# A change to a kernel

A Trainium2 kernel in raw Bass. Each change is traced through the code before it is run; then its result is given, and at the end why.

## The inputs

From the reference program:

~~~python
D_MODEL = 1024
BATCH = 1
SEQ = 512
DEPTH = 2
CHUNK = 64
N_MIXERS = 2
EPS = 1e-6
A_HEADS = 16
A_KV_HEADS = 4
A_GROUP = A_HEADS // A_KV_HEADS
A_HEAD_DIM = 64
A_WINDOW = 128
A_WIN_CHUNKS = A_WINDOW // CHUNK
A_BAND = A_WIN_CHUNKS * CHUNK
A_QKV_DIM = (A_HEADS + 2 * A_KV_HEADS) * A_HEAD_DIM
REL_BUCKETS = 32
REL_MAX_DIST = 128
B_HEADS = 4
B_KEY_DIM = D_MODEL // 2
B_VAL_DIM = D_MODEL
B_HK = B_KEY_DIM // B_HEADS
B_HV = B_VAL_DIM // B_HEADS
B_GATE_RANK = 16
B_GATE_NORM = 16.0
B_IN_DIM = 2 * B_KEY_DIM + 2 * B_VAL_DIM + B_GATE_RANK
D_FF = 2816
CONV_W = 3
N_A_LAYERS = (DEPTH + 1) // 2
N_B_LAYERS = DEPTH // 2
NEG = -1e30
kernel_name = "hybrid_swa_sink_gla_convffn"
_drawn_inputs = setup_inputs
def setup_inputs(seed: int = 0) -> dict:
    key = jax.random.key(seed)
    ks = jax.random.split(key, 20)
    f32 = jnp.float32
    nrm = lambda k, shape, scale: jax.random.normal(k, shape, f32) * scale
    return {
        "x": nrm(ks[0], (BATCH, SEQ, D_MODEL), 1.0),
        "mix_norm": 1.0 + nrm(ks[1], (DEPTH, D_MODEL), 0.05),
        "ffn_norm": 1.0 + nrm(ks[2], (DEPTH, D_MODEL), 0.05),
        "final_norm": 1.0 + nrm(ks[3], (D_MODEL,), 0.05),
        "rel_bias": nrm(ks[4], (REL_BUCKETS, A_HEADS), 0.5),
        "a_w_qkv": nrm(ks[5], (N_A_LAYERS, D_MODEL, A_QKV_DIM), D_MODEL ** -0.5),
        "a_sinks": nrm(ks[6], (N_A_LAYERS, A_HEADS), 0.5),
        "a_w_o": nrm(ks[7], (N_A_LAYERS, A_HEADS * A_HEAD_DIM, D_MODEL), (A_HEADS * A_HEAD_DIM) ** -0.5),
        "b_w_in": nrm(ks[8], (N_B_LAYERS, D_MODEL, B_IN_DIM), D_MODEL ** -0.5),
        "b_w_gate": nrm(ks[9], (N_B_LAYERS, B_GATE_RANK, B_KEY_DIM), B_GATE_RANK ** -0.5),
        "b_gate_bias": nrm(ks[10], (N_B_LAYERS, B_KEY_DIM), 0.1),
        "b_norm": 1.0 + nrm(ks[11], (N_B_LAYERS, B_HV), 0.05),
        "b_w_o": nrm(ks[12], (N_B_LAYERS, B_VAL_DIM, D_MODEL), B_VAL_DIM ** -0.5),
        "f_w_up": nrm(ks[13], (DEPTH, D_MODEL, 2 * D_FF), D_MODEL ** -0.5),
        "f_conv_w": nrm(ks[14], (DEPTH, CONV_W, D_FF), CONV_W ** -0.5),
        "f_conv_b": nrm(ks[15], (DEPTH, D_FF), 0.02),
        "f_w_down": nrm(ks[16], (DEPTH, D_FF, D_MODEL), D_FF ** -0.5),
    }
def setup_inputs(seed=0):
    import zlib
    import numpy as np
    out = dict(_drawn_inputs(seed))
    spreads = {}
    factors = {'a_sinks': 8.0, 'f_conv_b': 3.413}
    for name, (base, spread) in spreads.items():
        noise = np.random.default_rng([zlib.crc32(name.encode()), seed]).standard_normal(out[name].shape)
        drawn = base * np.exp(spread * noise) if base else spread * noise
        out[name] = __import__('jax').numpy.asarray(drawn.astype(out[name].dtype))
    for name, factor in factors.items():
        out[name] = (out[name] * factor).astype(out[name].dtype)
    return out
~~~

## The kernel

This version passes the check below. Parts that the changes do not touch are left out, as marked.

~~~python
from contextlib import ExitStack
import numpy as np
import concourse.bass as bass
from concourse import mybir
F32, F32R, U32 = mybir.dt.float32, mybir.dt.float32r, mybir.dt.uint32
ALU, ACT, AX = mybir.AluOpType, mybir.ActivationFunctionType, mybir.AxisListType
P = 128
T = 512
D = 1024
KT_D = D // P
FF = 2816
FT = FF // P
CHUNK = 64
# ... lines 14 to 16 left out
A_HEADS, KV, HD = 16, 4, 64
A_SCALE = HD ** -0.5
BH, HK, HV = 4, 128, 256
B_SCALE = HK ** -0.5
RANK = 16
LO = 32
GATE_NORM = 16.0
REL = 2 * P - 64
SLOTS = 4
TH = T // 2
# ... lines 27 to 32 stand in the diff
UP0 = 20
B_V, B_Q, B_K, B_G, B_O = 64, 72, 76, 80, 88
UP1 = 96
UP = (UP0, UP1)
F0, PAIRS = (0, 12), (6, 5)
AL_COUNT = (0, 2 * PAIRS[0] + 1)
AL_LAYER = 2 * (PAIRS[0] + PAIRS[1]) + 2
PRODUCTS = ("Z1", "W11", "W12", "Z2", "Z4", "Z3", "W22")
ROUNDS = ((("Z1", 0), ("W11", 0), ("W12", 0), ("Z2", 0), ("Z4", 0), ("Z3", 0)),
# ... lines 42 to 49 left out
B4, B5, B6, B7 = 4, 5, 6, 7
SETS = ((4, 5, 6), (7, 0, 1))
def trunk(nc, xT, gains, w_qkv, sinks, rel_bias, w_o, w_bin, w_ga, w_gate, b_norm, w_bo, w_up, conv_w, conv_b,
          w_down0, w_down1, onehot, ident, causal, causal_pair, out, bias_rows):
    with ExitStack() as ctx:
# ... lines 55 to 63 left out
        def sem(name):
            return ctx.enter_context(nc.semaphore(name))
        place_at[0] += (PHASE - place_at[0]) % ROW
        XH = place("XH", [P, KT_D, T], F32R)
        XL = place("XL", [P, KT_D, T], F32R)
        weights_at = place_at[0]
        KIB = 1024
        WH, WL, WRAW = [], [], []
        for slot, at in enumerate((42, 50, 0, 8)):
            at = weights_at + at * KIB
            WH.append(place(f"WH{slot}", [P, D], F32R, at=at))
            WL.append(place(f"WL{slot}", [P, D], F32R, at=at + 4 * KIB))
            WRAW.append(place(f"WRAW{slot}", [P, D], at=at + 4 * KIB))
# ... lines 77 to 96 left out
        STD = place("STD", [P, T])
# ... lines 98 to 151 left out
        TB = place("TB", [P, REL])
        HOT = place("HOT", [P, REL])
        RB = place("RB", [P, A_HEADS])
# ... lines 155 to 158 left out
        fifth_raw_a = place("FIFTH_RAW_A", [P, D], at=spare_at)
        fifth_lo_a = place("FIFTH_LO_A", [P, D], F32R, at=spare_at)
        fifth_hi_a = place("FIFTH_HI_A", [P, D], F32R, at=spare_at + 4 * D)
# ... lines 162 to 179 left out
        KUT = place("KUT", [P, 4, P])
        assert place_at[0] <= weights_at + 32 * KIB
        assert place_at[0] <= weights_at + 42 * KIB and max(end_a, end_b) <= end_ffn
        fifth_raw_b = nc.alloc_sbuf_tensor_at("FIFTH_RAW_B", [P, D], F32, offset=vtt_at)
        fifth_lo_b = nc.alloc_sbuf_tensor_at("FIFTH_LO_B", [P, D], F32R, offset=vtt_at)
        fifth_hi_b = nc.alloc_sbuf_tensor_at("FIFTH_HI_B", [P, D], F32R, offset=vtt_at + 4 * D)
        fifth = {A_O + 4: (fifth_raw_a, fifth_hi_a, fifth_lo_a), B_O + 4: (fifth_raw_b, fifth_hi_b, fifth_lo_b)}
        PS = ctx.enter_context(nc.psum_tensor("PS", [P, 8, T], F32))
        raw_landed = [sem(f"raw_landed{s}") for s in range(SLOTS)]
# ... lines 189 to 195 stand in the diff
        small_set = sem("small_set")
        xh_ready, xl_ready = sem("xh_ready"), sem("xl_ready")
        sq_ready, ss_ready = sem("sq_ready"), sem("ss_ready")
        ssh_ready, ssl_ready, onesr_ready = sem("ssh_ready"), sem("ssl_ready"), sem("onesr_ready")
        gah_ready, wgr_ready = sem("gah_ready"), sem("wgr_ready")
        ms_done, std_ready, r_ready = sem("ms_done"), sem("std_ready"), sem("r_ready")
        tb_done, tb_ready, rows_out, bias_in = sem("tb_done"), sem("tb_ready"), sem("rows_out"), sem("bias_in")
        bias_ready, k_dup = sem("bias_ready"), sem("k_dup")
# ... lines 204 to 250 left out
        def _(sp):
            def load(u, src):
                if u >= SLOTS:
                    sp.wait_ge(unit_done, u - SLOTS + 1)
                sp.dma_start(WRAW[u % SLOTS][:], src).then_inc(raw_landed[u % SLOTS], 16)
            def load_fifth(u, src):
                sp.wait_ge(hi_ready, u - SLOTS + 1)
                sp.dma_start(fifth[u][0][:], src).then_inc(raw_landed[0], 16)
            def load_all(u0, src, first, n):
                with sp.Fori(first, n - SLOTS + 1, SLOTS) as i:
                    for s in range(SLOTS):
                        sp.wait_ge(unit_done, i + (u0 + s - SLOTS + 1))
                        sp.dma_start(WRAW[s][:], src[bass.ds(i + s, 1)].rearrange("a p c -> p (a c)"))\
                          .then_inc(raw_landed[s], 16)
            def load_down(n, name):
                sp.dma_start(DRAW[name][:, 0:down_cols(n)], quarter(n, name)).then_inc(plain[name], 16)
            def load_21(n, name):
                sp.dma_start(with_sum(n, name)[:, 0:down_cols(n)], quarter(n, "W21"))\
                    .then_inc(first_half[name, n % 4], 16)
            def load_up(layer, chunk):
                u0, n = UP[layer], 4 * (2 * layer + chunk)
                first, last = 2 * F0[chunk], 2 * (F0[chunk] + 2 * PAIRS[chunk])
                load_all(u0, w_up[layer], first + (SLOTS if chunk else 0), last - SLOTS)
# ... lines 274 to 277 left out
                for j in range(last - SLOTS, last):
                    load(u0 + j, w_up[layer, j])
                for r in (1, 2):
                    sp.wait_ge(unit_done, u0 + last - SLOTS + r)
                    load_21(n + r, "Z1")
                    load_21(n + r, "Z3")
                sp.wait_ge(conv_ready, FT * layer + F0[chunk] + 2 * PAIRS[chunk])
                load_21(n + 3, "Z1")
                sp.wait_ge(unit_done, u0 + last)
                load_down(n, "W22")
            def load_round(n, src, next_unit):
                r = n % 4
                if r:
                    sp.wait_ge(down_done, COUNT[n - 1, "W22"])
                    load_down(n, "W22")
                if r < 3:
                    sp.wait_ge(down_done, COUNT[n, "W11"])
                    load_down(n + 1, "W11")
                    sp.wait_ge(down_done, COUNT[n, "W12"])
                    load_down(n + 1, "W12")
                if r == 0:
                    layer, chunk = n // 8, n // 4 % 2
                    sp.wait_ge(al_ready, AL_LAYER * layer + AL_COUNT[chunk] + 2 * PAIRS[chunk] + 1)
                    load_21(n + 3, "Z3")
                if src is not None and r == 2:
                    sp.wait_ge(down_lo["Z3"], n)
                    load(next_unit, src[0])
                    sp.wait_ge(down_lo["Z3"], n + 1)
                    load(next_unit + 1, src[1])
            def load_chunk(n0, src=None, next_unit=0):
                for n in range(n0, n0 + 4):
                    load_round(n, src, next_unit)
                if src is not None:
                    sp.wait_ge(down_done, COUNT[n0 + 3, "Z3"])
# ... lines 312 to 325 stand in the diff
            load_fifth(A_O + 4, w_o[4])
            for u in range(A_O + 5, UP0):
                load(u, w_o[u - A_O])
            load_up(0, 0)
            load_chunk(0, w_up[0, 2 * F0[1]:], UP0 + 2 * F0[1])
            load_up(0, 1)
            load_chunk(4, w_bin, B_V)
            load_all(B_V, w_bin, SLOTS, 24)
            for u in range(B_O, B_O + 4):
                load(u, w_bo[u - B_O])
            sp.wait_ge(vtt_done, 8)
            sp.wait_ge(kd_ready, 4)
            sp.wait_ge(ku_ready, 4)
# ... lines 339 to 346 left out
            for half, pieces in enumerate((((0, 3), (3, 5)), ((0, 1), (1, 3), (3, 5)))):
                tokens = slice(half * TH, (half + 1) * TH)
                for m0, m1 in pieces:
                    sp.wait_ge(fin_ready, DVE_TILES * half + m1)
                    sp.dma_start(out[:, m0:m1, tokens], X[:, m0:m1, tokens]).then_inc(out_written, 16)
                sp.wait_ge(pool_fin, (KT_D - DVE_TILES) * (half + 1))
                sp.dma_start(out[:, DVE_TILES:, tokens], X[:, DVE_TILES:, tokens]).then_inc(out_written, 16)
                sp.wait_ge(fin_ready, DVE_TILES * (half + 1))
                sp.dma_start(out[:, DVE_TILES - 1, tokens], X[:, DVE_TILES - 1, tokens]).then_inc(out_written, 16)
                stores += len(pieces) + 2
            sp.wait_ge(out_written, 16 * stores)
        @block.tensor
        def _(pe):
            mm = nc.tensor.matmul
            def product(s, bank, hi, lo, kbs, wkb, start=True, stop=True, part_ready=None, wh=None, wl=None):
                wh, wl = wh or WH[s], wl or WL[s]
                last = None
                for n, kb in enumerate(kbs):
                    if part_ready is not None:
                        pe.wait_ge(part_ready[0], part_ready[1] + kb + 1)
                    c = (wkb + n) * P
                    for w, x in ((wh, hi), (wh, lo), (wl, hi)):
                        last = mm(PS[:, bank], w[:, c:c + P], x[:, kb],
                                  start=start and n == 0 and w is wh and x is hi,
                                  stop=stop and n == len(kbs) - 1 and w is wl)
                return last
            def unit(u, s, hi, lo, bank=None, banks=4, evacuated=None, **kw):
                pe.wait_ge(lo_ready, u + 1)
                if evacuated is not None:
                    pe.wait_ge(*evacuated)
                elif not isinstance(u, int) or u >= 4:
                    pe.wait_ge(unit_evac, u - banks + 1)
                product(s, s if bank is None else bank, hi, lo, range(KT_D), 0, **kw).then_inc(unit_done, 1)
            def mean_square(st):
                if st == 0:
                    pe.wait_ge(ss_ready, KT_D)
                    mm(PS[:, B4], ONES, SS[:], start=True, stop=True).then_inc(ms_done, 1)
                    return
                pe.wait_ge(ssl_ready, st)
                mm(PS[:, B4], ONESR[:], SSH[:], start=True, stop=False)
                mm(PS[:, B4], ONESR[:], SSL[:], start=False, stop=True).then_inc(ms_done, 1)
# ... lines 388 to 392 left out
            def up_phase(layer, st, chunk):
                u0 = UP[layer] + 2 * F0[chunk]
                for j in range(SLOTS):
                    if chunk == 0:
                        unit(u0 + j, j, XH, XL, part_ready=(xl_ready, KT_D * st))
                    else:
# ... lines 399 to 401 left out
                        unit(u0 + j, j, XH, XL)
# ... lines 403 to 405 left out
                with pe.Fori(1, PAIRS[chunk], 1) as i:
                    unit(4 * i + u0, 0, XH, XL)
                    unit(4 * i + (u0 + 1), 1, XH, XL, evacuated=(value_ready, 2 * i + (gated - 1)))
                    unit(4 * i + (u0 + 2), 2, XH, XL)
                    unit(4 * i + (u0 + 3), 3, XH, XL, evacuated=(value_ready, 2 * i + gated))
            def down_product(n, name, bank, start, ready=None):
                pe.wait_ge(down_lo[name], n + 1)
                x = BLOCK[name]
                for kb in range(PAIRS[n // 4 % 2]):
                    if ready is not None:
                        pe.wait_ge(al_ready, ready(kb))
                    c = slice(kb * P, (kb + 1) * P)
                    for w, act_part in ((DH[name], AH), (DH[name], AL), (DL[name], AH)):
                        last = mm(PS[:, bank, 0:TH], w[:, c], act_part[:, kb, x],
# ... lines 420 to 423 left out
            def z1(n, ready=None):
                if n % 4 == 0:
                    pe.wait_ge(unit_done, chunk_end(n))
# ... lines 427 to 453 left out
            def down_phase(layer, chunk):
# ... lines 455 to 466 left out
                    w12(m)
                    z2(m)
                    z4(m)
                    z3(m)
                w11(n + 3)
                w22(n + 2)
                z1(n + 3)
                z2(n + 3)
# ... lines 475 to 494 stand in the diff
            pe.wait_ge(tb_ready, 1)
            pe.wait_ge(std_ready, 1)
            for bank, half, first in V_TILES:
                for f in range(2):
                    c = half * 2 * P + f * P
                    last = nc.tensor.transpose(PS[:, bank, c:c + P], VT[:, f, first:first + P], IDENT[:])
            last.then_inc(vt_done, 1)
            unit(5, 1, XH, XL)
            def scores(k):
# ... lines 504 to 512 left out
                for j in range(2):
                    for half in range(2):
                        q, keys = QT[:, g % 2, 2 * p + j], KT[:, g, half]
                        c = (2 * j + half) * P
                        first = max(2 * p - 1 + j, 0) * CHUNK
                        last = mm(PS[:, B4 + k % 2, c:c + P], q, keys[:, first:first + P], start=True, stop=True)
# ... lines 519 to 526 left out
            def values(k):
# ... lines 528 to 531 left out
                for j in range(2):
                    for half in range(2):
                        last = mm(PS[64 * half:64 * half + 64, B7, j * P:(j + 1) * P],
# ... lines 535 to 537 left out
            def out_part(u, kbs, hi, lo, start, stop):
                return product(u % 4, u % 4, hi, lo, kbs, kbs[0], start=start, stop=stop)
            for k in range(16):
                g, p = divmod(k, 4)
                if g < 3:
                    u = A_Q + 2 + k // 2
                    if k % 2 == 0:
                        pe.wait_ge(lo_ready, u + 1)
                        pe.wait_ge(unit_evac, u - 3)
                    last = out_part(u, range(4 * (k % 2), 4 * (k % 2) + 4), XH, XL, k % 2 == 0, k % 2 == 1)
                    if k % 2 == 1:
                        last.then_inc(unit_done, 1)
                else:
                    u = A_O + p
                    pe.wait_ge(lo_ready, u + 1)
# ... lines 553 to 561 left out
            out_part(A_O, range(4, 6), OH, OL, False, False)
            turn_probs(14)
            values(13)
            out_part(A_O + 1, range(4, 6), OH, OL, False, False)
            turn_probs(15)
            values(14)
            out_part(A_O + 2, range(4, 6), OH, OL, False, False)
            values(15)
            out_part(A_O + 3, range(4, 6), OH, OL, False, False)
            pe.wait_ge(ol_ready, 16)
            for u in range(A_O, A_O + 4):
                out_part(u, range(6, 8), OH, OL, False, True).then_inc(unit_done, 1)
            unit(A_O + 4, 0, OH, OL, wh=fifth[A_O + 4][1], wl=fifth[A_O + 4][2])
            for u in range(A_O + 5, A_O + 8):
                unit(u, u % 4, OH, OL)
# ... lines 577 to 583 left out
            for kb in range(KT_D):
                pe.wait_ge(xl_ready, 2 * KT_D + kb + 1)
                for x in (XH, XL):
                    last = mm(PS[:, B5], GA[:, kb], x[:, kb], start=kb == 0 and x is XH,
                              stop=kb == KT_D - 1 and x is XL)
            last.then_inc(ga_done, 1)
            def gate_logits(t):
# ... lines 591 to 595 left out
                mm(PS[:, B6 + t % 2], GAT[:, t * P:(t + 1) * P], WGR[:], start=True, stop=True).then_inc(z_done, 1)
            def cumulate(h):
# ... lines 598 to 600 left out
                for t in range(4):
                    last = mm(PS[:, B6 + h % 2, t * P:(t + 1) * P], GK[:, t, h * HK:(h + 1) * HK], CAUSAL[:],
# ... lines 603 to 616 left out
            for j in range(16):
                after_down(7, j)
                unit(B_V + j, j % 4, XH, XL)
# ... lines 620 to 629 left out
            def head_scores(h):
# ... lines 631 to 636 left out
                for p in range(4):
                    c = slice(p * P, (p + 1) * P)
                    mm(PS[:, B4, c], EN[:, h, c], EP[:, h, c], start=True, stop=True)
                    first, second = slice(p * P, p * P + CHUNK), slice(p * P + CHUNK, (p + 1) * P)
# ... lines 641 to 670 left out
            def head_square(h):
# ... lines 672 to 674 left out
                mm(PS[:, B4], ONES, SQ[:, 0], start=True, stop=True).then_inc(hms_done, 1)
            for h in range(BH):
# ... lines 677 to 684 left out
                pe.wait_ge(lo_ready, u + 2)
# ... lines 686 to 688 left out
                product((u + 1) % 4, 1, XH, XL, range(4, 8), 4, start=False).then_inc(unit_done, 1)
                outputs(h)
            for u in range(B_O, B_O + 4):
                pe.wait_ge(lo_ready, u + 1)
# ... lines 693 to 702 left out
            for u in range(B_O, B_O + 4):
                pe.wait_ge(yl_ready, 8)
                out_part(u, range(6, 8), YH, YL, False, True).then_inc(unit_done, 1)
# ... lines 706 to 736 left out
        def _(act):
            A = nc.scalar.activation
            def unit_hi(u, s, landed):
                act.wait_ge(raw_landed[s], landed)
                nc.scalar.copy(WH[s][:], WRAW[s][:]).then_inc(hi_ready, 1)
            def hi_unit(u):
                if u in fifth:
                    act.wait_ge(raw_landed[0], 16 * (u // 4) + 16)
                    nc.scalar.copy(fifth[u][1][:], fifth[u][0][:]).then_inc(hi_ready, 1)
                else:
                    unit_hi(u, u % 4, 16 * (u // 4) + 16)
            def after_wait(m):
                return slice(m, m + 1) if isinstance(m, int) else bass.ds(act.snap(m), 1)
            def x_hi(st, m):
                A(XH[:, m:m + 1, :], X[:, m:m + 1, :], ACT.Copy, scale=GAIN[:, st, m:m + 1]).then_inc(xh_ready, 1)
            def x_square(st, m):
                if KT_D * st + m >= 2:
                    act.wait_ge(ss_ready, m + (KT_D * st - 1))
                A(SQ[:, m % 2], X[:, m], ACT.Square).then_inc(sq_ready, 1)
            def x_tile(st, m, m_even=None):
# ... lines 757 to 760 left out
                if st < 4:
                    A(XH[:, tile, :], X[:, tile, :], ACT.Copy, scale=GAIN[:, st, tile]).then_inc(xh_ready, 1)
                A(SQ[:, par:par + 1, :], X[:, tile, :], ACT.Square).then_inc(sq_ready, 1)
            def std(st):
                if st:
                    act.wait_ge(ss_ready, KT_D * (st + 1))
                    nc.scalar.copy(SSH[:], SS[:]).then_inc(ssh_ready, 1)
                act.wait_ge(ms_done, st + 1)
                A(STD[:], PS[:, B4], ACT.Sqrt, bias=EPSC[:], scale=1.0 / D).then_inc(std_ready, 1)
# ... lines 770 to 777 left out
            def even_hi(layer, m, kb):
                act.wait_ge(t_ready, FT * layer + m + 1)
                pair = after_wait(kb)
                nc.scalar.copy(AH[:, pair, 0:2].rearrange("p o b t -> p (o b) t"), RW[:, 1:3]).then_inc(ah_ready, 1)
            def odd_hi(layer, m, kb):
                act.wait_ge(t_ready, FT * layer + m + 1)
                pair = after_wait(kb)
                nc.scalar.copy(AH[:, pair, 2:7].rearrange("p o b t -> p (o b) t"), RW[:, 3:8]).then_inc(ah_ready, 1)
            def weight_hi(n, name):
# ... lines 787 to 792 left out
                if name == "Z3" and n % 4 == 0:
                    act.wait_ge(unit_done, chunk_end(n))
                elif name == "Z3" or name == "Z1" and n % 4:
                    act.wait_ge(down_done, COUNT[n - 1, name])
                c = slice(0, down_cols(n))
                raw = with_sum(n, name) if name in ("Z1", "Z3") else DRAW[name]
                nc.scalar.copy(DH[name][:, c], raw[:, c]).then_inc(down_hi[name], 1)
            def up_steps(layer, chunk):
# ... lines 801 to 807 left out
                hi_unit(u0 + 3)
                gate_conv(layer, f0, 0)
                gate_silu(layer, f0, 0)
                hi_unit(u0 + 4)
# ... lines 812 to 821 left out
                hi_unit(u0 + 4 * pairs - 1)
# ... lines 823 to 833 left out
                nc.scalar.copy(AH[:, kb, 2:4], RW[:, 3:5]).then_inc(ah_ready, 1)
                act.wait_ge(nt2_ready, (FT * layer + f) // 2 + 1)
                act.wait_ge(t1_ready, (FT * layer + f) // 2 + 1)
                nc.scalar.copy(AH[:, kb, 4:6], RW[:, 5:7]).then_inc(ah_ready, 1)
                act.wait_ge(t_ready, FT * layer + f + 2)
                nc.scalar.copy(AH[:, kb, 6], RW[:, 7]).then_inc(ah_last, 1)
            def down_round(n, st, next_unit):
# ... lines 841 to 857 left out
                elif next_unit is not None:
                    hi_unit(next_unit)
                    hi_unit(next_unit + 1)
            def ffn(layer, st):
                u0, n = UP[layer], 8 * layer
                for j in range(2):
                    act.wait_ge(unit_evac, u0 - 1 + j)
                    x_tile(st, 6 + j)
                    if j == 0:
                        hi_unit(u0 + 2)
# ... lines 868 to 870 left out
                    down_round(n + r, None, u0 + 2 * F0[1])
                hi_unit(u0 + 2 * F0[1] + 2)
                up_steps(layer, 1)
                for r in range(4):
                    down_round(n + 4 + r, st + 1, None if layer else B_V)
                if layer == 0:
                    act.wait_ge(x_taken, COUNT[7, "W12"])
                    x_tile(st + 1, 6)
# ... lines 879 to 918 stand in the diff
                             (SINK[:], sinks), (CONVW[:], conv_w),
                             (CONVB[:], conv_b), (BNORM[:], b_norm), (WG[0:RANK, :], w_gate[0:RANK]),
                             (WG[RANK:RANK + 1, :], w_gate[RANK:RANK + 1]),
                             (WG[LO:LO + RANK, :], w_gate[0:RANK]), (WG[2 * LO:2 * LO + RANK, :], w_gate[0:RANK]),
                             (WG[3 * LO:3 * LO + RANK, :], w_gate[0:RANK]),
                             (WG[3 * LO + RANK:3 * LO + RANK + 1, :], w_gate[RANK:RANK + 1]), (GARAW[:], w_ga)):
                act.dma_start(dst, src).then_inc(consts, 16)
            act.wait_ge(rows_out, 16)
            for hh in range(2):
                for half in range(2):
                    rows = slice(64 * hh, 64 * hh + 64)
                    act.dma_start(BIAS[rows, :, 2 + half],
                                  bass.AP(tensor=bias_rows.tensor,
                                          offset=bias_rows.offset + (2 * hh + half) * 64 * REL + 63,
                                          ap=[[REL - 1, 64], [4 * 64 * REL, KV], [1, P]])).then_inc(bias_in, 16)
            for g in range(KV):
                if g % 2 == 0:
                    act.wait_ge(unit_evac, g // 2 + 1)
                here, there = slice(64 * (g % 2), 64 * (g % 2) + 64), slice(64 - 64 * (g % 2), 128 - 64 * (g % 2))
                act.dma_start(KT[there, g, 1 - g % 2], KT[here, g, g % 2]).then_inc(k_dup, 16)
            hi_unit(6)
            act.wait_ge(vt_done, 1)
            for bank, tiles in ((B5, V[:, 0, 0:2]), (B6, V[:, 0, 2:4]), (B7, V[:, 1, 1:3]), (B4, V[:, 1, 3:4])):
                n = 2 if bank != B4 else 1
                nc.scalar.copy(tiles, PS[:, bank, 0:2 * P * n].rearrange("p (t f) -> p t f", t=n)).then_inc(v_copied, 1)
            hi_unit(7)
# ... lines 945 to 952 left out
            def probs_copy(k):
# ... lines 954 to 956 left out
                nc.scalar.copy(PT[:, k % 2], PS[:, B6].rearrange("p (i c) -> p i c", i=4)).then_inc(pt_ready, 1)
            def o_view(k):
                return PS[:, B7, 0:2 * P].rearrange("p (j a q) -> p a j q", j=2, a=2)
# ... lines 960 to 962 left out
            def o_hi(k):
                act.wait_ge(pv_done, k + 1)
                nc.scalar.copy(o_tiles(OH, k), o_view(k)).then_inc(oh_ready, 1)
            for k in range(16):
# ... lines 967 to 972 left out
                if k % 2 == 0 and k <= 8:
                    hi_unit(8 + k // 2)
                elif 9 <= k <= 12 and k != 10:
                    hi_unit(k + 3 if k > 9 else 13)
                elif k == 14:
                    hi_unit(A_O + 4)
# ... lines 979 to 982 left out
            for m in range(6):
                act.wait_ge(unit_evac, A_O + m + 1)
                x_tile(1, m)
                if m >= 1:
                    hi_unit(A_O + 4 + m)
            ffn(0, 1)
            std(2)
            def decays(h):
                act.wait_ge(cum_done, h + 1)
                nc.scalar.copy(EU[:, h], PS[:, B6 + h % 2]).then_inc(c_copied, 1)
# ... lines 993 to 997 left out
            def values_copy(j):
                act.wait_ge(vtt_done, j + 1)
                nc.scalar.copy(VV[:, :, j * P:(j + 1) * P], PS[:, B4 + j % 2].rearrange("p (t f) -> p t f", t=4))\
# ... lines 1001 to 1011 left out
            for j in range(16):
                hi_unit(B_V + j + 3)
# ... lines 1014 to 1020 left out
            def head_keys(h):
                act.wait_ge(kut_done, h + 1)
                nc.scalar.copy(KUT[:], PS[:, B5].rearrange("p (i c) -> p i c", i=4)).then_inc(kut_ready, 1)
            def head_outputs(h):
                for vt, o in ((0, EN), (1, EU)):
                    act.wait_ge(o_done, 2 * h + vt + 1)
                    nc.scalar.copy(o[:, h], PS[:, 2 + vt]).then_inc(act_step, 1)
# ... lines 1028 to 1030 left out
            def head_std(h):
# ... lines 1032 to 1034 left out
                A(STD[:], PS[:, B4], ACT.Sqrt, bias=EPSC[:], scale=1.0 / HV).then_inc(hstd_ready, 1)
# ... lines 1036 to 1038 left out
            def head_hi(h):
                for vt in range(2):
                    act.wait_ge(y_ready, 2 * h + vt + 1)
                    nc.scalar.copy(YH[:, 2 * h + vt], (EN if vt == 0 else EU)[:, h]).then_inc(yh_ready, 1)
            for h in range(BH):
                u = B_G + 2 * h
                hi_unit(u + 3)
# ... lines 1046 to 1051 left out
                hi_unit(u + 4)
# ... lines 1053 to 1066 left out
            for half in range(2):
# ... lines 1068 to 1076 left out
                A(RMS[:, 2 * half:2 * half + 2], PS[:, END_BANKS[half][0], 0:2], ACT.Sqrt, bias=EPSC[:],
                  scale=1.0 / D).then_inc(std_ready, 1)
        @block.vector
        def _(dve):
            tt, stt, ts = nc.vector.tensor_tensor, nc.vector.scalar_tensor_tensor, nc.vector.tensor_scalar
# ... lines 1082 to 1086 left out
            def lo(u, s):
                dve.wait_ge(hi_ready, u + 1)
                tt(WL[s][:], WRAW[s][:], WH[s][:].bitcast(F32), ALU.subtract).then_inc(lo_ready, 1)
            def lo_unit(u):
                if u in fifth:
                    raw, high, low = fifth[u]
                    dve.wait_ge(hi_ready, u + 1)
                    tt(low[:], raw[:], high[:].bitcast(F32), ALU.subtract).then_inc(lo_ready, 1)
                else:
                    lo(u, u % 4)
            def tile_of(m):
                return slice(m, m + 1) if isinstance(m, int) else bass.ds(m, 1)
            def x_lo(st, m):
                tile = tile_of(m)
                dve.wait_ge(xh_ready, m + (KT_D * st + 1))
                stt(XL[:, tile, :], X[:, tile, :], GAIN[:, st, tile], XH[:, tile, :].bitcast(F32),
                    ALU.mult, ALU.subtract).then_inc(xl_ready, 1)
            def x_add(u_last, m, bank, n=1):
                tile = tile_of(m)
                dve.wait_ge(unit_done, u_last + 1)
                tt(X[:, tile, :], PS[:, bank:bank + 1], X[:, tile, :], ALU.add).then_inc(unit_evac, n)
            def square_lo(st):
                dve.wait_ge(ssh_ready, st)
                tt(SSL[:], SS[:], SSH[:].bitcast(F32), ALU.subtract).then_inc(ssl_ready, 1)
            def inverse_rms(st):
                dve.wait_ge(std_ready, st + 1)
                nc.vector.reciprocal(R[:], STD[:]).then_inc(r_ready, 1)
                dve.wait_ge(r_ready, st + 1)
            def evacuate_gate(layer, m, par):
                dve.wait_ge(unit_done, UP[layer] + 2 * m + 1)
                tt(GS[:, par, 2:T + 2], PS[:, 2 * par], R[:], ALU.mult).then_inc(unit_evac, 2)
# ... lines 1118 to 1126 left out
            def values(layer, m, par):
                dve.wait_ge(unit_done, UP[layer] + 2 * m + 2)
                tt(RW[:, 3 * par:3 * par + 2], halves(PS[:, 2 * par + 1]), halves(R[:]), ALU.mult)\
                    .then_inc(value_ready, 1)
            def gated(layer, m, par):
# ... lines 1132 to 1134 left out
                tt(rows, rows, halves(CV[:, par]), ALU.mult).then_inc(gated_ready, 1)
# ... lines 1136 to 1138 left out
            def even_sums(layer, m):
                gated(layer, m, 0)
                stt(RW[:, 2], RW[:, 1], -1.0, RW[:, 0], ALU.mult, ALU.subtract).then_inc(t_ready, 1)
            def odd_sums(layer, chunk, m, kb):
                gated(layer, m, 1)
                tt(RW[:, 5], RW[:, 3], RW[:, 2], ALU.add).then_inc(nt2_ready, 1)
                tt(RW[:, 6], RW[:, 0], RW[:, 3], ALU.subtract).then_inc(t1_ready, 1)
                dve.wait_ge(nt2_ready, kb + ((FT * layer + F0[chunk]) // 2 + 1))
                stt(RW[:, 7], RW[:, 5], -1.0, RW[:, 4], ALU.mult, ALU.subtract).then_inc(t_ready, 1)
            def even_lo(layer, chunk, kb):
                dve.wait_ge(ah_ready, 2 * kb + (AL_LAYER * layer + AL_COUNT[chunk] + 1))
                tt(parts(AL, kb, 0, 2), RW[:, 1:3], parts(AH, kb, 0, 2).bitcast(F32), ALU.subtract).then_inc(al_ready, 1)
            def odd_lo(layer, chunk, kb):
                dve.wait_ge(ah_ready, 2 * kb + (AL_LAYER * layer + AL_COUNT[chunk] + 2))
                tt(parts(AL, kb, 2, 7), RW[:, 3:8], parts(AH, kb, 2, 7).bitcast(F32), ALU.subtract).then_inc(al_ready, 1)
            def last_lo(layer, chunk, kb, first, end):
                dve.wait_ge(ah_ready, 2 * kb + (AL_LAYER * layer + AL_COUNT[chunk] + 2 + (first > 2)))
# ... lines 1156 to 1159 left out
            def weight_lo(n, name):
# ... lines 1161 to 1163 left out
                tt(DL[name][:, c], raw[:, c], DH[name][:, c].bitcast(F32), ALU.subtract).then_inc(down_lo[name], 1)
            def sum_z2(n):
# ... lines 1166 to 1170 left out
                tt(DRAW["Z2"][:, c], with_sum(n, "Z1")[:, c], DRAW["W11"][:, c], ALU.add).then_inc(summed["Z2"], 1)
            def sum_z4(n):
# ... lines 1173 to 1176 left out
                else:
                    dve.wait_ge(unit_done, chunk_end(n) - 1)
                c = slice(0, down_cols(n))
                tt(DRAW["Z4"][:, c], DRAW["Z2"][:, c], DRAW["W12"][:, c], ALU.add).then_inc(summed["Z4"], 1)
            def take(n, name, bank, m, tokens, op, behind=None):
# ... lines 1182 to 1185 left out
                tt(x, x, PS[:, SETS[n % 2][bank], 0:TH], op).then_inc(x_taken, 1)
# ... lines 1187 to 1201 left out
            def up_steps(layer, chunk):
# ... lines 1203 to 1216 left out
                lo_unit(u0 + 3)
                convolve(layer, f0, 0)
                values(layer, f0, 0)
                lo_unit(u0 + 4)
# ... lines 1221 to 1234 left out
                lo_unit(u0 + 4 * pairs - 1)
# ... lines 1236 to 1252 left out
            def down_rounds(n, st, next_unit):
# ... lines 1254 to 1306 left out
                if next_unit is not None:
                    lo_unit(next_unit)
# ... lines 1309 to 1313 left out
                if next_unit is not None:
                    lo_unit(next_unit + 1)
            def ffn(layer, st):
                u0, n = UP[layer], 8 * layer
                for j in range(2):
                    x_add(u0 - 2 + j, 6 + j, 2 + j)
                    if j == 0:
                        lo_unit(u0 + 1)
                    x_lo(st, 6 + j)
                square_lo(st)
                lo_unit(u0 + 2)
                inverse_rms(st)
                up_steps(layer, 0)
                down_rounds(n, None, u0 + 2 * F0[1])
                take_w12(n + 3)
                take_w22(n + 3)
                lo_unit(u0 + 2 * F0[1] + 2)
                up_steps(layer, 1)
                down_rounds(n + 4, None if layer else st + 1, None if layer else B_V)
                if layer == 0:
                    take_w12(n + 7)
                    take_w22(n + 7)
# ... lines 1336 to 1360 stand in the diff
                for half in range(2):
# ... lines 1362 to 1369 stand in the diff
                lo_unit(5 + t)
            def queries(u):
                dve.wait_ge(unit_done, u + 1)
                by_chunk = lambda t: t.rearrange("p (c q) -> p c q", q=CHUNK)
                a = CHUNK * (u % 2)
                tt(QT[:, (u - A_Q) // 2 % 2, :, a:a + CHUNK], by_chunk(PS[:, u % 4]), by_chunk(R[:]), ALU.mult)\
                    .then_inc(unit_evac, 1)
            dve.wait_ge(consts, 16 * CONSTS)
            queries(A_Q)
            lo_unit(7)
            queries(A_Q + 1)
            def softmax_max(k):
# ... lines 1382 to 1388 left out
                bias = items(bias) if p == 0 else bias[:, 2 * P:].unsqueeze(1).to_broadcast([P, 2, 2 * P])
# ... lines 1390 to 1393 left out
                sink = SINK[:, g:g + 1, :].to_broadcast([P, 2, 2])
                two = lambda t: t[:, b].rearrange("p (j h) -> p j h", j=2)
                link(tt(two(MX), two(MX), sink, ALU.max))
                tt(two(SM), sink, two(MX), ALU.subtract)
                ts(NM[:, b], MX[:, b], -1.0, None, ALU.mult).then_inc(max_ready, 1)
            def softmax_divide(k):
                b = k % 2
                dve.wait_ge(exp_done, k + 1)
                link(tt(RD[:, b], SUM[:, b], ES[:, b], ALU.add))
                link(nc.vector.reciprocal(RD[:, b], RD[:, b]))
                tt(PB[:, b], PB[:, b], RD[:, b].unsqueeze(2).to_broadcast([P, 4, P]), ALU.mult).then_inc(p_ready, 1)
            def o_lo(k):
# ... lines 1406 to 1408 left out
                tt(view(OL), PS[:, B7, 0:2 * P].rearrange("p (j a q) -> p a j q", j=2, a=2), view(OH).bitcast(F32),
                   ALU.subtract).then_inc(ol_ready, 1)
            for k in range(16):
# ... lines 1412 to 1417 left out
                if k % 2 == 0 and 2 <= k <= 10:
                    lo_unit(7 + k // 2)
                elif 11 <= k <= 13:
                    lo_unit(k + 2)
# ... lines 1422 to 1425 left out
            lo_unit(A_O + 4)
            o_lo(14)
            o_lo(15)
            for m in range(6):
                x_add(A_O + m, m, m % 4)
                if m >= 2:
                    lo_unit(A_O + 3 + m)
# ... lines 1433 to 1438 left out
            link(tt(KS[:, 0], PS[:, B5], R[:], ALU.mult))
            for first in GA_ROWS:
                rows = slice(first, first + RANK)
                nc.vector.tensor_copy(GAT[rows, :], KS[rows, 0]).then_inc(gah_ready, 1)
            dve.wait_ge(gah_ready, 4)
            rows = slice(2 * LO, 2 * LO + RANK)
            tt(GAT[rows, :], KS[rows, 0], GAT[rows, :].bitcast(F32), ALU.subtract).then_inc(ga_ready, 1)
            def log_gates(t):
                dve.wait_ge(act_step, 3 * (t - t % 2) + t % 2 + 5)
                stt(GK[:, t], PS[:, B6 + t % 2], 0.0, GT[:, t, 1], ALU.min, ALU.subtract).then_inc(gk_ready, 1)
# ... lines 1449 to 1451 left out
            def to_last(h):
# ... lines 1453 to 1455 left out
                tt(chunks, CL[:, h].unsqueeze(2).to_broadcast([P, NCH, CHUNK]), chunks, ALU.subtract).then_inc(d_ready, 1)
            for j in range(16):
                u = B_V + j
                dve.wait_ge(unit_done, u + 1)
                if j < 8:
                    if j >= 2:
                        dve.wait_ge(vtt_done, j - 1)
                    tt(VTT[:, j % 2], PS[:, j % 4], R[:], ALU.mult).then_inc(unit_evac, 1)
# ... lines 1464 to 1467 left out
                else:
# ... lines 1469 to 1471 left out
                    tt(KS[:, h % 2], PS[:, j % 4], R[:], ALU.mult).then_inc(unit_evac, 1)
                    dve.wait_ge(unit_evac, u + 1)
                    dve.wait_ge(ln_ready, h + 1)
                    tt(EN[:, h], KS[:, h % 2], EN[:, h], ALU.mult).then_inc(kd_ready, 1)
                    link(tt(DEC2[:, h], *by_pair(DEC[:, h]), ALU.mult))
                lo_unit(u + 3)
# ... lines 1478 to 1483 left out
            def mask(h):
# ... lines 1485 to 1487 left out
                nc.vector.copy_predicated(AM[:, h % 2], CAUSAL2[:].bitcast(U32).unsqueeze(1).to_broadcast([P, 4, P]),
# ... lines 1489 to 1498 left out
            def head_norm(h):
                dve.wait_ge(hstd_ready, h + 1)
                link(nc.vector.reciprocal(STD[:], STD[:]))
                for vt, o in ((0, EN), (1, EU)):
                    link(stt(o[:, h], o[:, h], BNORM[:, vt:vt + 1], STD[:], ALU.mult, ALU.mult))
                    dve.wait_ge(sg_ready, 2 * h + vt + 1)
                    tt(o[:, h], o[:, h], SG[:, 2 * h + vt], ALU.mult).then_inc(y_ready, 1)
            def head_lo(h):
                for vt, o in ((0, EN), (1, EU)):
                    dve.wait_ge(yh_ready, 2 * h + vt + 1)
                    tt(YL[:, 2 * h + vt], o[:, h], YH[:, 2 * h + vt].bitcast(F32), ALU.subtract).then_inc(yl_ready, 1)
            for h in range(BH):
# ... lines 1511 to 1515 left out
                dve.wait_ge(unit_done, u + 1)
                tt(SG[:, 2 * h], PS[:, 0], R[:], ALU.mult).then_inc(unit_evac, 1)
                states(h)
                dve.wait_ge(unit_done, u + 2)
                tt(SG[:, 2 * h + 1], PS[:, 1], R[:], ALU.mult).then_inc(unit_evac, 1)
# ... lines 1521 to 1534 left out
            def last_square(half, behind):
# ... lines 1536 to 1538 left out
                tt(SQ[:, 1, tokens], last, last, ALU.mult).then_inc(last_sq_ready, 1)
            def last_inverse(half):
# ... lines 1541 to 1543 left out
                for t in (2 * half, 2 * half + 1):
                    ts(STD[:, t * P:(t + 1) * P], IDENT[:], RMS[:, t:t + 1], None, ALU.mult).then_inc(diag_ready, 1)
# ... lines 1546 to 1566 left out
        def _(pool):
# ... lines 1568 to 1603 left out
            nc.gpsimd.memset(STD[:, 0:P], 1.0).then_inc(ones_set, 1)
            pool.wait_ge(ones_set, 1)
# ... lines 1606 to 1635 left out
            nc.gpsimd.tensor_tensor(WGR[low, :], WG[low, :], WGR[low, :].bitcast(F32), ALU.subtract).then_inc(wgr_ready, 1)
# ... lines 1637 to 1696 left out
def kernel(x, mix_norm, ffn_norm, final_norm, rel_bias, a_w_qkv, a_sinks, a_w_o, b_w_in, b_w_gate, b_gate_bias,
# ... lines 1698 to 1706 left out
    w_qkv = np.concatenate([w[:, nq:], w[:, :nq]], axis=1)
# ... lines 1708 to 1733 left out
    bias_rows = nc.dram_tensor("bias_rows", (A_HEADS, 64 * REL), F32, kind="Internal").ap()
# ... lines 1735 to 1737 left out
~~~

## The check

Each version is built for the chip and then run in the instruction-level simulator with its race detector on. The run must end, and the outputs must be finite and agree with the reference within bounds. A version can fail by a data race, a semaphore race, a deadlock, NaN or inf, wrong values, a read of memory that it has not written, or a refusal by the build. The simulator fills memory that was never written with NaN and refuses most reads of bytes that still belong to an earlier tile. The race detector takes semaphore waits and drains, with what follows from them, as order. Queue order serves between TensorE's matmuls and transposes, except in the row-tile case below; on another engine it does not order a compute instruction's write after an earlier compute instruction's read, whatever the distance. It also counts as data races, when nothing orders them, two engines on one PSUM bank and 32-partition quadrant, reads included; two matmuls from different row tiles of one tiling mode into one bank and quadrant; and two Pool instructions in which different Q7 cores both read or both write the same 16 partitions, the cores being counted from each operand's start partition. A wait on an engine's compute instruction covers its earlier compute instructions. Most reads of SBUF or PSUM bytes last written under another tensor's name are refused, padding included.

## Change 1, to the kernel above

~~~diff
--- before.py
+++ after.py
@@ -27,6 +27,7 @@
 FIRST = 2 * P
 POOL_SQUARES = 3
 LANDED = {0: 0, 1: 1, 2: 2, 4: 3, 6: 4}
+WARMING = 14
 DVE_TILES = 6
 ROW, PHASE = 512, 128
 A_K, A_V, A_Q, A_O = 0, 2, 4, 12
@@ -189,7 +190,8 @@
         hi_ready, lo_ready = sem("hi_ready"), sem("lo_ready")
         unit_done = sem("unit_done")
         unit_evac = sem("unit_evac")
-        first_landed, first_hi, first_lo = sem("first_landed"), sem("first_hi"), sem("first_lo")
+        first_landed = [sem(f"first_landed{u}") for u in range(SLOTS)]
+        first_hi, first_lo = sem("first_hi"), sem("first_lo")
         x_landed = [sem(f"x_landed{i}") for i in range(5)]
         gain_landed, rel_landed, consts = sem("gain_landed"), sem("rel_landed"), sem("consts")
         ones_set, eps_set = sem("ones_set"), sem("eps_set")
@@ -312,14 +314,21 @@
                     load(next_unit + 2, src[2])
                     sp.wait_ge(down_done, COUNT[n0 + 3, "W22"])
                     load(next_unit + 3, src[3])
-            sp.dma_start(WRAW[0][:, 0:FIRST], w_qkv[0, :, 0:FIRST]).then_inc(first_landed, 16)
+            def load_first(u):
+                sp.dma_start(WRAW[u][:, 0:FIRST], w_qkv[u, :, 0:FIRST]).then_inc(first_landed[u], 16)
+            def load_rest(u):
+                sp.dma_start(WRAW[u][:, FIRST:D], w_qkv[u, :, FIRST:D]).then_inc(raw_landed[u], 16)
             sp.dma_start(X[:, 0], xT[:, 0]).then_inc(x_landed[0], 16)
+            for u in range(1, SLOTS):
+                load_first(u)
             sp.dma_start(X[:, 1], xT[:, 1]).then_inc(x_landed[1], 16)
-            sp.dma_start(WRAW[0][:, FIRST:D], w_qkv[0, :, FIRST:D]).then_inc(raw_landed[0], 16)
             sp.dma_start(X[:, 2:4], xT[:, 2:4]).then_inc(x_landed[2], 16)
+            load_rest(0)
             sp.dma_start(X[:, 4:6], xT[:, 4:6]).then_inc(x_landed[3], 16)
             sp.dma_start(X[:, 6:8], xT[:, 6:8]).then_inc(x_landed[4], 16)
-            for u in range(1, A_O):
+            for u in range(1, SLOTS):
+                load_rest(u)
+            for u in range(SLOTS, A_O):
                 load(u, w_qkv[u])
             for u in range(A_O, A_O + 4):
                 load(u, w_o[u - A_O])
@@ -475,20 +484,26 @@
                 z4(n + 3)
                 z3(n + 3)
                 w12(n + 3)
-            pe.wait_ge(first_lo, 1)
-            product(0, 0, XH, XL, range(0, FIRST // P), 0, stop=False, part_ready=(xl_ready, 0))
-            pe.wait_ge(lo_ready, 1)
-            product(0, 0, XH, XL, range(FIRST // P, 8), FIRST // P, start=False, part_ready=(xl_ready, 0))\
-                .then_inc(unit_done, 1)
+            def rest(u, kbs, **kw):
+                pe.wait_ge(lo_ready, u + 1)
+                return product(u, u, XH, XL, kbs, kbs[0], start=False, **kw)
+            pe.wait_ge(ones_set, 1)
+            for n in range(WARMING):
+                mm(PS[:, B7, 0:P], STD[:, 0:P], STD[:, 0:P], start=True, stop=True)
+            early = FIRST // P
+            for kb in range(early):
+                for u in range(SLOTS):
+                    pe.wait_ge(first_lo, u + 1)
+                    product(u, u, XH, XL, range(kb, kb + 1), kb, start=kb == 0, stop=False, part_ready=(xl_ready, 0))
+            rest(0, range(early, 8), part_ready=(xl_ready, 0)).then_inc(unit_done, 1)
             pe.wait_ge(rel_landed, 32)
             mm(PS[0:A_HEADS, B5, 0:REL], RB[0:32, :], HOT[0:32, :], start=True, stop=True).then_inc(tb_done, 1)
-            unit(1, 1, XH, XL)
-            pe.wait_ge(lo_ready, 3)
-            product(2, 2, XH, XL, range(0, 4), 0, stop=False)
+            rest(1, range(early, 8)).then_inc(unit_done, 1)
+            rest(2, range(early, 5), stop=False)
             pe.wait_ge(onesr_ready, 1)
             mean_square(0)
-            product(2, 2, XH, XL, range(4, 8), 4, start=False).then_inc(unit_done, 1)
-            unit(3, 3, XH, XL)
+            rest(2, range(5, 8)).then_inc(unit_done, 1)
+            rest(3, range(early, 8)).then_inc(unit_done, 1)
             unit(4, 0, XH, XL)
             pe.wait_ge(consts, 16 * CONSTS)
             pe.wait_ge(unit_evac, A_V + 2)
@@ -879,40 +894,54 @@
                     hi_unit(B_V + 2)
                     act.wait_ge(x_taken, COUNT[7, "W22"])
                     x_tile(st + 1, 7)
+            act.dma_start(WRAW[0][:, 0:FIRST], w_qkv[0, :, 0:FIRST]).then_inc(first_landed[0], 16)
             act.dma_start(GAIN[:], gains).then_inc(gain_landed, 16)
             act.dma_start(RB[0:32, :], rel_bias).then_inc(rel_landed, 16)
             act.dma_start(HOT[0:32, :], onehot).then_inc(rel_landed, 16)
             act.wait_ge(eps_set, 1)
             nc.scalar.copy(WARM[:, 0:1], EPSC[:])
             nc.scalar.copy(ONESR[:], STD[:, 0:P]).then_inc(onesr_ready, 1)
-            act.wait_ge(first_landed, 16)
-            nc.scalar.copy(WH[0][:, 0:FIRST], WRAW[0][:, 0:FIRST]).then_inc(first_hi, 1)
-            act.wait_ge(gain_landed, 16)
-            for m in range(KT_D):
+            def first_part(u):
+                act.wait_ge(first_landed[u], 16)
+                nc.scalar.copy(WH[u][:, 0:FIRST], WRAW[u][:, 0:FIRST]).then_inc(first_hi, 1)
+            def rest_part(u):
+                act.wait_ge(raw_landed[u], 16)
+                nc.scalar.copy(WH[u][:, FIRST:D], WRAW[u][:, FIRST:D]).then_inc(hi_ready, 1)
+            def first_x(m):
                 if m in LANDED:
                     act.wait_ge(x_landed[LANDED[m]], 16)
                 x_hi(0, m)
-                if m == 1:
-                    act.wait_ge(raw_landed[0], 16)
-                    nc.scalar.copy(WH[0][:, FIRST:D], WRAW[0][:, FIRST:D]).then_inc(hi_ready, 1)
-                if m in (3, 5):
-                    x_square(0, (m - 3) // 2)
-            hi_unit(1)
-            for m in range(2, KT_D):
-                x_square(0, m)
-                if m == 3:
-                    hi_unit(2)
-                if m == 7:
-                    hi_unit(3)
-                if m == 5:
-                    act.wait_ge(tb_done, 1)
-                    nc.scalar.copy(TB[0:A_HEADS, :], PS[0:A_HEADS, B5, 0:REL]).then_inc(tb_ready, 1)
-                    act.wait_ge(tb_ready, 1)
-                    act.dma_start(bias_rows.rearrange("h (q r) -> h q r", q=64),
-                                  TB[0:A_HEADS, :].rearrange("h (o r) -> h o r", o=1).to_broadcast([A_HEADS, 64, REL]))\
-                       .then_inc(rows_out, 16)
+            first_part(0)
+            act.wait_ge(gain_landed, 16)
+            first_x(0)
+            for u in range(1, SLOTS):
+                first_part(u)
+            for m in range(1, 4):
+                first_x(m)
+            x_square(0, 0)
+            rest_part(0)
+            first_x(4)
+            first_x(5)
+            x_square(0, 1)
+            first_x(6)
+            first_x(7)
+            rest_part(1)
+            x_square(0, 2)
+            x_square(0, 3)
+            rest_part(2)
+            x_square(0, 4)
+            x_square(0, 5)
+            rest_part(3)
+            x_square(0, 6)
+            act.wait_ge(tb_done, 1)
+            nc.scalar.copy(TB[0:A_HEADS, :], PS[0:A_HEADS, B5, 0:REL]).then_inc(tb_ready, 1)
+            act.wait_ge(tb_ready, 1)
+            act.dma_start(bias_rows.rearrange("h (q r) -> h q r", q=64),
+                          TB[0:A_HEADS, :].rearrange("h (o r) -> h o r", o=1).to_broadcast([A_HEADS, 64, REL]))\
+               .then_inc(rows_out, 16)
+            x_square(0, 7)
+            hi_unit(4)
             std(0)
-            hi_unit(4)
             hi_unit(5)
             act.wait_ge(small_set, 1)
             for dst, src in ((IDENT[:], ident), (CAUSAL[:], causal), (CAUSAL2[:], causal_pair),
@@ -1336,25 +1365,41 @@
                     x_lo(st + 1, 6)
                     x_lo(st + 1, 7)
                     lo_unit(B_V + 2)
-            first = slice(0, FIRST)
-            dve.wait_ge(first_hi, 1)
-            tt(WL[0][:, first], WRAW[0][:, first], WH[0][:, first].bitcast(F32), ALU.subtract).then_inc(first_lo, 1)
-            dve.wait_ge(gain_landed, 16)
-            for m in range(KT_D):
+            def first_part(u):
+                dve.wait_ge(first_hi, u + 1)
+                c = slice(0, FIRST)
+                tt(WL[u][:, c], WRAW[u][:, c], WH[u][:, c].bitcast(F32), ALU.subtract).then_inc(first_lo, 1)
+            def rest_part(u):
+                dve.wait_ge(hi_ready, u + 1)
+                c = slice(FIRST, D)
+                tt(WL[u][:, c], WRAW[u][:, c], WH[u][:, c].bitcast(F32), ALU.subtract).then_inc(lo_ready, 1)
+            def first_x(m):
                 if m in LANDED:
                     dve.wait_ge(x_landed[LANDED[m]], 16)
                 x_lo(0, m)
-                if m == 1:
-                    rest = slice(FIRST, D)
-                    dve.wait_ge(hi_ready, 1)
-                    tt(WL[0][:, rest], WRAW[0][:, rest], WH[0][:, rest].bitcast(F32), ALU.subtract).then_inc(lo_ready, 1)
-            lo_unit(1)
-            lo_unit(2)
-            for m in range(POOL_SQUARES, KT_D):
+            def add_square(m):
                 dve.wait_ge(sq_ready, m + 1)
                 dve.wait_ge(ss_ready, m)
                 tt(SS[:], SS[:], SQ[:, m % 2], ALU.add).then_inc(ss_ready, 1)
-            lo_unit(3)
+            first_part(0)
+            dve.wait_ge(gain_landed, 16)
+            first_x(0)
+            for u in range(1, SLOTS):
+                first_part(u)
+            for m in range(1, 4):
+                first_x(m)
+            rest_part(0)
+            for m in range(4, KT_D):
+                first_x(m)
+            rest_part(1)
+            add_square(3)
+            rest_part(2)
+            add_square(4)
+            add_square(5)
+            rest_part(3)
+            add_square(6)
+            add_square(7)
+            lo_unit(4)
             inverse_rms(0)
             for t in range(2):
                 dve.wait_ge(unit_done, A_K + t + 1)
@@ -1362,8 +1407,6 @@
                     rows = slice(64 * half, 64 * half + 64)
                     last = tt(KT[rows, 2 * t + half, half], PS[rows, t], R[rows], ALU.mult)
                 last.then_inc(unit_evac, 1)
-                if t:
-                    lo_unit(4)
             for t in range(2):
                 dve.wait_ge(unit_done, A_V + t + 1)
                 tt(VT[:, t], PS[:, 2 + t], R[:], ALU.mult).then_inc(unit_evac, 1)
~~~

### Trace

**Step 1. The hunks in order.**
- Constants: `WARMING = 14` is new.
- Semaphores: `first_landed` becomes a list of four; `first_hi` and `first_lo` stay single and now count to 4.
- SP: columns 0:256 of units 1 to 3 go out early to `WRAW[u]`, and columns 256:1024 follow on `raw_landed[u]`. The first part of unit 0 moves to the ACT queue.
- PE: 14 matmuls of `STD[:, 0:P]` go into bank B7, columns 0:128. Units 0 to 3 are interleaved over kb 0 and 1 into banks 0 to 3, then finished by `rest`.
- ACT: split copies, squares reordered, `hi_unit(4)` before `std(0)`.
- DVE: split subtractions, squares reordered, `lo_unit(4)` before `inverse_rms(0)` and removed from the K loop.

**Step 2. Semaphore counts for the split loads.** Each `first_landed[u]` receives one DMA of 16: u=0 from ACT, u=1 to 3 from SP. `act.wait_ge(first_landed[u], 16)` needs that whole DMA. `raw_landed[u]` gets 16 from `load_rest(u)`, then 16 from `load(u + 4)`. Could the second DMA help meet `act.wait_ge(raw_landed[u], 16)`? `load(4)` waits for `unit_done` 1, which follows `lo_ready` 1, which follows `hi_ready` 1, raised after that wait. The same holds for loads 5, 6 and 7 with `unit_done` 2, 3 and 4. `hi_unit(4)` waits for 16 * 1 + 16 = 32 on `raw_landed[0]`, the two DMAs together. No wait can be met by the wrong mix.

**Step 3. Bytes of the shared slots.** `WRAW[u]` and `WL[u]` lie at the same address. DVE `first_part(u)` writes `WL[u]` columns 0:256 over raw data while `load_rest(u)` may still be writing columns 256:1024. These are disjoint column ranges, all 4-byte types. ACT has finished reading raw columns 0:256 by `first_hi` u+1. `rest_part(u)` reads `WRAW[u]` columns 256:1024, last written under the name `WRAW`, and turns them into `WL`. PE reads `WL[u]` columns 0:256 only after `first_lo` u+1, and the others only after `lo_ready` u+1. Each read therefore finds its own tensor's name. ACT writing `WH[u]` columns 256:1024 while PE reads 0:256 is disjoint as well.

**Step 4. PE accumulation.** `early` = 2. At kb=0, u=0 to 3 the waits are `first_lo` 1 to 4 and `xl_ready` 1; the column is (0+0)*128 and `start` is true only on wh with hi. At kb=1 the column is 128, `start` is false, and `xl_ready` 2 is awaited. Does interleaving disturb the accumulation flags? The PSUM page of the Trainium skill says that the first matmul's flag clears bits over its own bank, and the four groups are in banks 0, 1, 2 and 3. `rest(0, range(2, 8))` uses `wkb` = 2, columns 256 to 896, and waits up to `xl_ready` 8. `rest(2, range(2, 5), stop=False)` and `rest(2, range(5, 8))` use columns 256 to 512 and 640 to 896. Units 1 and 3 cover 2 to 7. Every kb appears once per unit, and `unit_done` rises 1, 2, 3, 4 in unit order. Units 1 to 3 need no `part_ready` in `rest`, since PE has already waited for `xl_ready` 8.

**Step 5. The warming matmuls.** `pe.wait_ge(ones_set, 1)` precedes them; Pool's `memset(STD[:, 0:P], 1.0).then_inc(ones_set, 1)` writes exactly the 128 columns read. Operands are F32, 128 by 128, and the output is 512 bytes of one bank. The results, 128.0, are not read in the printed lines before B7 is rewritten.
Who next writes STD? ACT's `std(0)` writes it after `ms_done` 1, raised by a later PE matmul, and a wait on that covers the earlier reads. ACT's `ONESR` copy only reads STD. Who next touches B7? PE's own transposes come next; ACT reads it after `vt_done`. The 14 writes to the same bytes are one engine in queue order with full row tiles. Pool's unprinted lines after the memset cannot be checked for another write to STD; none is shown.

**Step 6. Squares and possible deadlock.** `x_square(0, m)` for m≥2 waits for `ss_ready` m-1, which protects `SQ[m % 2]`. Pool owns sums 0 to 2, DVE 3 to 7.
- ACT: sq0, rest0, x4, x5, sq1, x6, x7, rest1, sq2 (ss 1), sq3 (ss 2), rest2, sq4 (ss 3), sq5 (ss 4), rest3, sq6 (ss 5), `tb_done`, sq7 (ss 6).
- DVE: x0 to x7 interleaved with rest0, rest1, add3, rest2, add4, add5, rest3, add6, add7.

add3 needs `sq_ready` 4, reached with Pool's help alone. rest2 needs `hi_ready` 3, which precedes sq4. sq5 needs add3, already done. rest3 needs `hi_ready` 4 after sq5, which needs no later DVE work. sq6 needs add4, sq7 needs add5; add7 then needs sq7. `tb_done` comes from PE after `rest(0)`, which needs rest0 and all eight `xl_ready`; DVE gives those before add3. The chain advances.

**Step 7. The mean square and the moved unit 4.** PE waits inside `mean_square(0)` for `ss_ready` 8, after `rest(2, 2..5)` with `lo_ready` 3, which DVE gives before add4. So no circle arises there.
`lo_unit(4)` waits for `hi_ready` 5; ACT's `hi_unit(4)` waits for `load(4)`, held only by `unit_done` 1. Neither waits for R or `ms_done`. DVE's write of `WL[0]` is after PE's unit 0 by the chain `unit_done`, DMA, `raw_landed`, `hi_ready`.
PE's `unit(4, 0, ...)` needs `lo_ready` 5 and `unit_evac` 1. The latter is the K evacuation at t=0, after `inverse_rms(0)`, which needs `std_ready` 1 from ACT; ACT needs only `ms_done`. All of these precede unit 4.

**Step 8. The removed lines.** The old `unit(1, ...)` and `unit(3, ...)` were replaced by `rest`, with the same `unit_done` increments. The old `lo_unit(4)` inside `if t:` moved earlier; `lo_unit(5 + t)` still follows as fifth and sixth, so `lo_ready` stays in order. `hi_unit(5)` still follows `std(0)` and waits for `raw_landed[1]` 32, from `load(5)` after `unit_done` 2.

**Step 9. PSUM neighbours.** DVE reads bank 0 while PE may work in banks 1 to 3; bank 0 is rewritten only after `unit_evac` 1. ACT reads B5 after `tb_done` while PE is in banks 1 to 4. The transposes that may rewrite B5 still wait for `tb_ready` 1. No pair shares a bank unordered.

**Step 10. Weighing.** No fault was found in the printed lines. The riskiest new access is PE's reading of STD ahead of its reuse; `pe.wait_ge(ones_set, 1)` closes its start, and `act.wait_ge(ms_done, st + 1)` closes its end. The remaining doubt lies in unprinted Pool lines and the total semaphore count, which grows by three. The forecast is that the version passes.

Verdict before the run: it passes the check (chance of passing: 90 in 100).

### Result

The version passed the check. It also gave the right result on a Trainium2 chip.

## Why change 1 passed

A near version deadlocked:

~~~text
DeadlockException: Deadlock detected!
simulate(): machine quiescent with 10 timeline(s) still parked — deadlock:
  The program has branches, so an instruction said to be still to come may never run.
  Core 0: ACT is stuck at I-5843 (TensorCopy, kernel.py:905): first_landed0 (Sem108) is 0 and must be >= 16. Nothing found on this core adds to it.
  Core 0: DVE is stuck at I-7278 (TensorTensor, kernel.py:1370): first_hi (Sem112) is 0 and must be >= 1. ACT I-5843 (TensorCopy, kernel.py:905) would add 1, but ACT is stuck at it; 3 more instructions would add to it.
[cut]
~~~

From that version to this one:

~~~diff
--- before.py
+++ after.py
@@ -895,4 +895,5 @@
                     act.wait_ge(x_taken, COUNT[7, "W22"])
                     x_tile(st + 1, 7)
+            act.dma_start(WRAW[0][:, 0:FIRST], w_qkv[0, :, 0:FIRST]).then_inc(first_landed[0], 16)
             act.dma_start(GAIN[:], gains).then_inc(gain_landed, 16)
             act.dma_start(RB[0:32, :], rel_bias).then_inc(rel_landed, 16)
~~~

The fragile place is the first part of unit 0. The change makes `first_landed` a list of four, and SP's early loop `for u in range(1, SLOTS)` calls `load_first(u)` only for units 1 to 3. `first_landed[0]` therefore depends on one line at the head of the ACT queue: `act.dma_start(WRAW[0][:, 0:FIRST], w_qkv[0, :, 0:FIRST]).then_inc(first_landed[0], 16)`. It stands ahead of ACT's own `act.wait_ge(first_landed[u], 16)` in `first_part(0)`, so ACT issues the copy before it waits on it.

The near version lacks just that line. Its message says ACT is stuck at I-5843, `first_landed0` is 0, must be at least 16, and nothing found on the core adds to it. DVE is stuck at I-7278 on `first_hi`, which that ACT instruction would raise. Likely PE then starves on `first_lo`; that part of the message is cut.

The rule comes from the message and the code: a wait needs an increment that can be reached. The rest of the split also holds: `load_rest(u)` gives `raw_landed[u]` its first 16, and `load(u + 4)` adds the next only after `unit_done`, so neither wait can be met by the wrong DMA.

The trace in hindsight. The forecast was right. Step 2 decided it: it counts one DMA of 16 per `first_landed[u]` and names u=0 as coming "from ACT", the line the near version lacks. Step 6 rightly follows the squares to the end.

Step 8 is false in "still follows as fifth and sixth": units 0 to 4 give `lo_ready` 1 to 5, so `lo_unit(5 + t)` gives the sixth and seventh increments. The order it concludes still holds.

Step 5 rested on left-out Pool lines for STD. The pass settles that doubt and the semaphore total for the simulator; the right result on the chip is one run there. Step 10 ranked the STD read as riskiest, while the near version's break lay in the moved DMA.

To carry over. When a change splits one semaphore into one per slot and moves one slot's DMA to another engine's queue, find for every slot the increment that meets its wait, and check that an engine waiting on its own DMA issues it before the wait.
